# A change to a kernel

A Trainium2 kernel in raw Bass. Each change is traced through the code before it is run; then its result is given, and at the end why.

## The inputs

From the reference program:

~~~python
D_MODEL = 1024
BATCH = 1
SEQ = 256
DEPTH = 2
HEAD_DIM = 64
ROPE_THETA = 500000.0
ROT_DIM = HEAD_DIM // 4
GRID_W = 64
EPS = 1e-6
NEG_INF = -1e30
QBLK = 128
A_HEADS = 3 * D_MODEL // (4 * HEAD_DIM)
A_WIDTH = A_HEADS * HEAD_DIM
A_PATTERNS = ((128, 1), (512, 4), (2048, 16))
B_GROUP_DIM = 64
B_GROUPS = D_MODEL // (4 * B_GROUP_DIM)
B_WIDTH = B_GROUPS * B_GROUP_DIM
B_CHUNK = 128
EVEN_IN = 3 * A_WIDTH + 2 * B_WIDTH
C_HEADS = D_MODEL // (2 * HEAD_DIM)
C_Q_RANK = D_MODEL // 4
C_KV_RANK = D_MODEL // 8
C_NOPE = HEAD_DIM
C_ROPE = HEAD_DIM // 2
C_V = HEAD_DIM
D_HEADS = D_MODEL // (2 * HEAD_DIM)
D_KV_HEADS = 2
D_GROUP = D_HEADS // D_KV_HEADS
D_THETA = 10000.0
ODD_IN = C_Q_RANK + C_KV_RANK + C_ROPE + (D_HEADS + 2 * D_KV_HEADS) * HEAD_DIM
N_EXPERTS = 16
EC_FACTOR = 2
EXPERT_FF = 512
N_Q_HEADS = 8
N_KV_HEADS = 2
GROUP = N_Q_HEADS // N_KV_HEADS
WINDOW = 128
ATTN_BLOCK = WINDOW
Q_WIDTH = N_Q_HEADS * HEAD_DIM
KV_WIDTH = N_KV_HEADS * HEAD_DIM
def setup_inputs(seed=0):
    out = dict(first_inputs(seed))
    for name, value in second_inputs(seed + 1).items():
        if name != "x":
            out[name + "_2"] = value
    return out
def setup_inputs(seed=0):
    import zlib
    import numpy as np
    out = dict(_drawn_inputs(seed))
    spreads = {}
    factors = {'even_gmlp_norm': 2.966,
     'even_b_spatial': 2.881,
     'odd_cq_norm': 8.0,
     'odd_ckv_norm': 8.0,
     'odd_dq_norm': 8.0,
     'odd_dk_norm': 8.0,
     'norm_ffn1_2': 4.677,
     'norm_mix_2': 3.495,
     'norm_ffn2_2': 5.541,
     'attn_sinks_2': 18.126,
     'conv_ln_g_2': 22.343,
     'conv_ln_b_2': 23.126,
     'gate_a_b_2': 51.319,
     'gate_x_b_2': 33.801,
     'norm_final_2': 22.141,
     'conv_b_b_2': 8.0,
     'lru_conv_b_2': 4.944,
     'rel_bias_2': 3.226}
    for name, (base, spread) in spreads.items():
        noise = np.random.default_rng([zlib.crc32(name.encode()), seed]).standard_normal(out[name].shape)
        drawn = base * np.exp(spread * noise) if base else spread * noise
        out[name] = jnp.asarray(drawn.astype(out[name].dtype))
    for name, factor in factors.items():
        out[name] = (out[name] * factor).astype(out[name].dtype)
    return out
~~~

## The kernel

This version passes the check below. Parts that the changes do not touch are left out, as marked.

~~~python
from contextlib import ExitStack
import concourse.bass as bass
import numpy as np
from concourse import mybir
F32 = mybir.dt.float32
F32R = mybir.dt.float32r
ACT = mybir.ActivationFunctionType
ALU = mybir.AluOpType
AX = mybir.AxisListType
P = 128
T = 256
NT = T // P
D = 1024
KD = D // P
SLOT = 4096
RING = 6
EPS, LN_EPS = 1e-6, 1e-5
OFF = -1e30
E, CAP = 16, 32
GRP = P // CAP
FF = 2816
FT = FF // P
UNITS = 3 * FT
UNIT = SLOT // 4
SPLIT = 4
HD = 64
A_HEADS, C_HEADS, G_HEADS, S_HEADS = 12, 8, 8, 8
# ... lines 28 to 34 left out
START, N_SLOTS = {}, 0
# ... lines 36 to 44 left out
    at, out = 0, {}
# ... lines 46 to 51 left out
SPAN = 512
def build(nc, stream, ahead, params, consts, buckets, final_rows, x_in, out):
    ctx = ExitStack()
    with ctx:
        def sb(name, shape, dt=F32):
            return ctx.enter_context(nc.sbuf_tensor(name, shape, dt))
        def sem(name):
            return ctx.enter_context(nc.semaphore(name))
# ... lines 60 to 62 left out
        xn = sb("xn", [P, NT, D])
# ... lines 64 to 71 left out
        stat = sb("stat", [P, 256])
        ones = sb("ones", [E, T])
        bank = [ctx.enter_context(nc.psum_tensor(f"bank{i}", [P, 512], F32)) for i in range(8)]
        spread = nc.dram_tensor("spread", [8, SPAN], F32)
# ... lines 76 to 81 left out
        W = work
# ... lines 83 to 94 left out
        act_hi, act_lo = part("act_hi", work_base, 3072, [2, T]), part("act_lo", work_base, 3584, [2, T])
        unit_hi, unit_lo = part("unit_hi", work_base, 5632, [SPLIT, UNIT]), part("unit_lo", work_base, 9728, [SPLIT, UNIT])
        few_hi, few_lo = part("few_hi", cat_base, 0, [2, UNIT]), part("few_lo", work_base, 12312, [2, UNIT])
# ... lines 98 to 102 left out
        x_loaded = sem("x_loaded")
        slot_in = [sem(f"slot_in{i}") for i in range(RING)]
# ... lines 105 to 112 stand in the diff
        turned = sem("turned")
        turn_out = [sem("turn_out_act"), sem("turn_out_dve")]
        turn_src = sem("turn_src")
        proj_done = [sem("proj0_done"), sem("proj1_done")]
        proj_free = [sem("proj0_free"), sem("proj1_free")]
# ... lines 118 to 143 left out
        scattered = sem("scattered")
        scatter_added = sem("scatter_added")
# ... lines 146 to 149 left out
        unit_used = sem("unit_used")
# ... lines 151 to 174 left out
        final_in = sem("final_in")
# ... lines 176 to 188 left out
        def step(eng, ins):
            ins.then_inc(dve_step, 1)
            dve_steps[0] += 1
            eng.wait_ge(dve_step, dve_steps[0])
# ... lines 193 to 279 left out
        pcur = region(12288, (T,))
        ybuf = region(12544, (D,))
# ... lines 282 to 293 left out
        TURNS, TURN_AT = [], {}
        for name, groups in (("n0", norm_groups(0)), ("a", A_GROUPS), ("cat_a", gated_group()), ("n1", norm_groups(1)),
                             ("n2", norm_groups(2)), ("c1", C1_GROUPS), ("c2", C2_GROUPS), ("c3", C3_GROUPS),
                             ("n3", norm_groups(3)), ("n4", norm_groups(4)), ("n5", norm_groups(5)),
                             ("s1", S1_GROUPS), ("cat_s", cat_groups(2)), ("n6", norm_groups(6)),
                             ("n7", norm_groups(7)), ("n8", norm_groups(8)), ("n9", norm_groups(9))):
            TURN_AT[name] = (len(TURNS), len(TURNS) + len(groups))
            TURNS += groups
        SPLIT_TURNS = ("n0", "cat_a", "n2", "n4", "cat_s", "n6", "n7", "n9")
        TURN_DONE, totals = [], {}
        for name, (first, end) in TURN_AT.items():
# ... lines 305 to 308 left out
        def turn_pe(pe, name, lo=0, hi=None):
            first, end = TURN_AT[name]
            for g in range(first + lo, end if hi is None else first + hi):
                if g >= 4:
                    pe.wait_ge(*TURN_DONE[g - 4])
                for src, at, rows, cols in TURNS[g][0]:
                    out = bank[g % 4][0:rows, at:at + cols]
                    if name == "s1" and g == end - 1:
                        last = nc.tensor.matmul(out, src, flip, start=True, stop=True)
                    else:
                        last = nc.tensor.transpose(out, src, ident)
                last.then_inc(turned, 1)
        def turn_evac(eng, which, name):
            for g in range(*TURN_AT[name]):
# ... lines 323 to 325 left out
                for dst, (rows, at, n), gain in TURNS[g][1]:
                    src = bank[g % 4][0:rows, at:at + n]
# ... lines 328 to 335 left out
        def split_evac(eng, which, name, j):
# ... lines 337 to 341 left out
            low = cat_lo if name.startswith("cat") else norm_lo
            for kk in range(2):
                k = 2 * j + kk
                src, high = bank[g % 4][:, kk * T:(kk + 1) * T], hT_hi[:, k, :]
# ... lines 346 to 354 left out
        def turns_out(eng, name):
            first, end = TURN_AT[name]
# ... lines 357 to 362 left out
        def down_unit(f):
            return min(3 * f + 4, UNITS - 1)
        PASS = 8
        PASS_UNITS = 3 * PASS
        STAGE_UNITS = {"a_in": 24, "a_out": 8, "c_in": 12, "c_out": 8, "ffn0": UNITS, "s_out": 8, "ffn1": UNITS,
                       "ffn2": UNITS, "r_out": 8, "ffn3": UNITS}
        def slot_end(name, u):
# ... lines 370 to 375 stand in the diff
            LOW_BASE[name] = sum(low_count(i, STAGE_UNITS[i] - 1) for i in LOW_BASE)
        def raw_unit(name, u):
            return slot(START[name] + u // 4)[:, (u % 4) * UNIT:(u % 4 + 1) * UNIT]
# ... lines 379 to 392 stand in the diff
            n = START[name] + u // 4
            v.wait_ge(hi_done, UNIT_BASE[name] + u + 1 + PASS_UNITS * it)
            low = nc.vector.tensor_tensor(low_buf(name, u), raw_unit(name, u), high_buf(name, u).bitcast(F32),
                                          ALU.subtract)
            low.then_inc(slot_used[n % RING] if slot_end(name, u) else lo_done, 1)
        def high_ready(pe, name, u, it=0):
            pe.wait_ge(hi_done, UNIT_BASE[name] + u + 1 + PASS_UNITS * it)
# ... lines 400 to 405 left out
        PROJ, PROJ_AT = [], {}
        SPLIT_PROJ = {"a_in": "n0", "a_out": "cat_a", "c_in": "n2", "c_out": "cat_c", "s_out": "cat_s", "r_out": None}
        TURNED_FROM = {"cat_a": 3, "cat_c": 4, "cat_s": 2}
        def left_ready(pe, name, j):
# ... lines 410 to 414 left out
            else:
                pe.wait_ge(*TURN_DONE[TURN_AT[turns][0] + j - TURNED_FROM.get(turns, 0)])
        def plain(n, width, last=True):
# ... lines 418 to 422 left out
        def stage(name, items):
# ... lines 424 to 439 left out
        def split_stage(m):
            for name in SPLIT_PROJ:
                first, end = PROJ_AT[name]
# ... lines 443 to 448 left out
        def freed(m, t):
            return sum(1 for i in range(m + 1) if i not in UNCOUNTED and not (i in LAST_ADDS and (t == 1 or split_stage(i)[0] in TAILS)))
# ... lines 451 to 464 left out
        def split_proj_pe(pe, name, after=None):
            first, end = PROJ_AT[name]
            left_lo = norm_lo if name in ("a_in", "c_in") else cat_lo
            for m in range(first, end):
# ... lines 469 to 492 left out
                for j in range(4):
# ... lines 494 to 511 left out
                    mm.then_inc(unit_used, 1)
                    if after is not None:
                        after(m - first, j)
        def split_proj(eng, which, name, dst=None, midway=None, after=None, among=None, evac=None):
# ... lines 516 to 537 left out
        def proj_out(eng, m, t):
            if split_stage(m):
                name, c = split_stage(m)
                eng.wait_ge(unit_used, UNIT_BASE[name] + 4 * c + 4)
# ... lines 542 to 546 left out
        def proj_copy_one(eng, m, t, dst, scalar=None):
            proj_out(eng, m, t)
            src = proj_bank(m, t)[:, 0:PROJ[m][4]]
            if len(dst.shape) == 3:
                src = src.rearrange("p (h c) -> p h c", h=dst.shape[1])
            if t == 0 or scalar:
                nc.scalar.activation(dst, src, ACT.Copy).then_inc(proj_free[t], 1)
            else:
                nc.vector.tensor_copy(dst, src).then_inc(proj_free[t], 1)
        def proj_copy(eng, name, t, dst):
            first, end = PROJ_AT[name]
            for m in range(first, end):
                proj_copy_one(eng, m, t, dst(m - first))
        def projected(eng, name):
            m = PROJ_AT[name][1] - 1
            eng.wait_ge(proj_free[0], freed(m, 0))
            eng.wait_ge(proj_free[1], freed(m, 1))
        def residual_add(v, name):
            first, end = PROJ_AT[name]
            for m in range(first, end):
# ... lines 567 to 636 stand in the diff
        HEADS = {
            "a": [(qkA[h // 2][half_rows(h), :], qkA[6 + h // 2][half_rows(h), :],
# ... lines 639 to 652 left out
        def pair_stat(g, what):
            at = 20 * (g % 3) + 4 * ("top", "sums", "sink", "sink_exp", "rsum").index(what)
# ... lines 655 to 675 left out
        def weigh_pe(pe, name, i):
            g, heads = PAIR_AT[name] + i, HEADS[name][2 * i:2 * i + 2]
            ge(pe, cat_low, g - 1)
            for s in range(NT):
                for hh in range(2):
                    if s == 0:
                        pe.wait_ge(probsT_done, 2 * g + hh + 1)
                    at = hh * NT * T + s * T
                    mm = nc.tensor.matmul(bank[2 + g % 2][64 * hh:64 * hh + 64, 0:T], heads[hh][2](s),
                                          PROBS_T[name][:, g % 2, at:at + T], start=(s == 0), stop=(s == NT - 1),
                                          skip_group_check=True)
# ... lines 687 to 799 left out
        def rope(v, items, half, signal=None, at=TMP, scratch=W):
# ... lines 801 to 843 left out
                nc.vector.tensor_tensor(gate_v, gate_v, pc("gmlp").unsqueeze(1).to_broadcast([P, NT, 256]),
                                        ALU.mult).then_inc(gating_in, 1)
# ... lines 846 to 908 left out
        C_IN = PROJ_AT["c_in"][0]
# ... lines 910 to 1052 left out
        def moe_pe(pe, l, n0):
# ... lines 1054 to 1079 left out
            def group(g, first):
                seen = 4 * l + g
                later = 0 if first else 32 * (g - 1)
                for e in range(GRP):
# ... lines 1084 to 1096 left out
                    for half, n in enumerate((na, nb)):
                        w = weights(half, n).rearrange("p (k m c) -> p k m c", k=4, m=2)
                        for kk in range(4):
                            for j in range(4):
                                mm = nc.tensor.matmul(bank[4 + e % 2][32 * j:32 * j + 32, 0:256],
# ... lines 1102 to 1104 left out
                                                      skip_group_check=True)
# ... lines 1106 to 1109 left out
                    pe.wait_ge(expert_act, 4 * seen + e + 1)
                    nc.tensor.transpose(bank[6][:, 0:P], act_e[:, e % 2, :], ident).then_inc(expert_turned, 1)
                    pe.wait_ge(expert_actT, 4 * seen + e + 1)
                    w = weights(2, nd).rearrange("p (j c) -> p j c", j=4)
                    if e >= 1:
                        pe.wait_ge(y_out[0], 4 * seen + e)
                        pe.wait_ge(y_out[1], 4 * seen + e)
                    for j in range(4):
                        for i in range(4):
                            mm = nc.tensor.matmul(bank[7][32 * i:32 * i + 32, 0:256],
                                                  actT_e[:, e % 2, j * CAP:(j + 1) * CAP],
                                                  w[:, j, i * 256:(i + 1) * 256], start=(j == 0), stop=(j == 3),
                                                  skip_group_check=True)
# ... lines 1123 to 1127 left out
                if first:
                    pe.wait_ge(route_act, a + 2)
# ... lines 1130 to 1140 stand in the diff
                pe.wait_ge(scatter_added, 4 * l + g)
                gather_pe(pe, lambda t: pick_g[:, t, :])
                pe.wait_ge(hcur_out[0], 4 * l + 1 + g)
                pe.wait_ge(hcur_out[1], 4 * l + 1 + g)
                group(g, False)
        def hcur_act(act, l, q, g=0):
            act.wait_ge(gathered, 8 * l + 1 + 2 * g)
            for k in range(4):
                last = nc.scalar.activation(hcur[:, k, :], bank[0][:, k * P:(k + 1) * P], ACT.Copy,
                                            scale=gains[:, q, k:k + 1])
            last.then_inc(hcur_out[0], 1)
        def moe_act(act, l, n0):
# ... lines 1153 to 1160 left out
            def others():
                act.wait_ge(route_pe, s + 4)
                nc.scalar.activation(pcur, bank[0][:, 0:T], ACT.Copy)
                nc.scalar.activation(putT[:, 1, :], bank[0][:, T:2 * T], ACT.Copy).then_inc(route_act, 1)
            def group(g, first):
                seen = 4 * l + g
                for e in range(GRP):
                    nd = moe_slots(n0, e, first)[2]
                    act.wait_ge(expert_gu, 4 * seen + e + 1)
                    nc.scalar.activation(silu_e[:, e % 2, :], bank[4 + e % 2][:, 0:P], ACT.Silu).then_inc(expert_silu, 1)
                    if e == 0:
                        act.wait_ge(scattered, seen + 1)
                    if first and e == 2:
                        act.wait_ge(ahead_used, AHEAD * (l + 1))
                    else:
                        act.wait_ge(slot_used[nd % RING], nd // RING + 1 + (0 if first else 2 * (g - 1)))
                    for i in range(2):
                        last = nc.scalar.activation(ybuf[32 * e:32 * e + 32, i * 256:(i + 1) * 256],
                                                    bank[7][32 * i:32 * i + 32, 0:256], ACT.Copy)
                    last.then_inc(y_out[0], 1)
                    if first and e == 1:
                        others()
                    if first and e == 2 and l == 1:
                        act.dma_start(W[:, 0:D], bass.AP(tensor=final_rows.tensor, offset=0, ap=[[0, P], [1, D]]))\
                           .then_inc(final_in, 16)
# ... lines 1186 to 1189 left out
        def hcur_dve(v, l, q, g=0):
            v.wait_ge(gathered, 8 * l + 2 + 2 * g)
            for k in range(4, KD):
                last = nc.vector.tensor_scalar(hcur[:, k, :], bank[1][:, (k - 4) * P:(k - 3) * P], gains[:, q, k:k + 1],
                                               None, ALU.mult)
            last.then_inc(hcur_out[1], 1)
        def moe_dve(v, l, n0):
# ... lines 1197 to 1207 left out
            src, dst = scan_a, scan_b
            for _ in range(CAP // 8):
                step(v, nc.vector.max(top8, src))
                step(v, nc.vector.match_replace(dst, top8, src, -1.0))
                src, dst = dst, src
# ... lines 1213 to 1215 left out
            nc.vector.tensor_scalar(placed, placed, -1.0, None, ALU.add).then_inc(route_dve, 1)
# ... lines 1217 to 1225 left out
            for t in range(NT):
                last = nc.vector.tensor_tensor(pickg[:, t, :].rearrange("p (e c) -> p e c", e=E),
                                               pick[:, t, :].rearrange("p (e c) -> p e c", e=E),
                                               aff[:, t, :].unsqueeze(2).to_broadcast([P, E, CAP]), ALU.mult)
            last.then_inc(route_dve, 1)
            def others():
# ... lines 1232 to 1238 stand in the diff
                    v.wait_ge(expert_silu, 4 * seen + e + 1)
                    nc.vector.tensor_tensor(act_e[:, e % 2, :], silu_e[:, e % 2, :], bank[4 + e % 2][:, P:2 * P],
                                            ALU.mult).then_inc(expert_act, 1)
                    v.wait_ge(expert_turned, 4 * seen + e + 1)
                    nc.vector.tensor_copy(actT_e[:, e % 2, :], bank[6][:, 0:P]).then_inc(expert_actT, 1)
                    if e == 0:
                        v.wait_ge(scattered, seen + 1)
                    if first and e == 2:
                        v.wait_ge(ahead_used, AHEAD * (l + 1))
                    else:
                        v.wait_ge(slot_used[nd % RING], nd // RING + 1 + (0 if first else 2 * (g - 1)))
                    for i in range(2, 4):
                        last = nc.vector.tensor_copy(ybuf[32 * e:32 * e + 32, i * 256:(i + 1) * 256],
                                                     bank[7][32 * i:32 * i + 32, 0:256])
# ... lines 1253 to 1268 stand in the diff
            with pool.Fori(1, E // GRP) as g:
                pool.wait_ge(scattered, 4 * l + g + 1)
# ... lines 1271 to 1284 stand in the diff
                        pe.wait_ge(*TURN_DONE[turns + k // 2])
                    nc.tensor.matmul(out, high[:, k, :], hT_hi[:, k, :], start=(k == 0), stop=False)
                    nc.tensor.matmul(out, high[:, k, :], norm_lo[:, k, :], start=False, stop=False)
                low_ready(pe, name, u, it)
                for k in range(KD):
                    mm = nc.tensor.matmul(out, low[:, k, :], hT_hi[:, k, :], start=False, stop=(k == KD - 1))
                mm.then_inc(unit_used, 1)
            def gate_up(f, it=0):
                if f >= 4:
                    pe.wait_ge(ffn_act, base + f - 3 + PASS * it)
                hidden(f, gate_unit(f), 0, it)
# ... lines 1296 to 1326 stand in the diff
            gate_up(1)
            down(0)
            with pe.Fori(0, 2) as it:
# ... lines 1330 to 1336 left out
        def ffn_act_engine(act, i):
            base, name = FT * i, f"ffn{i}"
            def tile(f, it=0):
# ... lines 1340 to 1343 left out
                act.wait_ge(unit_used, UNIT_BASE[name] + up_unit(f) + 1 + PASS_UNITS * it)
# ... lines 1345 to 1356 left out
        def ffn_dve(v, i):
            base, name = FT * i, f"ffn{i}"
            def tile(f, it=0):
# ... lines 1360 to 1364 left out
                if f >= 2:
                    v.wait_ge(unit_used, UNIT_BASE[name] + down_unit(f - 2) + 1 + PASS_UNITS * it)
                up = bank[4 + f % 4][:, T:2 * T]
                nc.vector.tensor_tensor(act_f[:, f % 2, :], silu_f[:, f % 2, :], up, ALU.mult).then_inc(ffn_product, 1)
                nc.vector.tensor_tensor(act_hi[:, f % 2, :], silu_f[:, f % 2, :], up, ALU.mult).then_inc(ffn_product, 1)
# ... lines 1370 to 1376 left out
            with v.Fori(0, 2) as it:
                for f in range(2, 2 + PASS):
# ... lines 1379 to 1393 stand in the diff
        def tap_parts(c, j):
            return glu[:, c, j:j + T], conv_s[c], convw[:, c, j:j + 1]
        def s_mix_pe(pe):
            n0 = START["s_in"]
            places = [(n0, 0, P), (n0, 2 * P, 3 * P), (n0 + 1, 0, P), (n0 + 1, 2 * P, 3 * P)]
            for c, (n, av, ag) in enumerate(places):
# ... lines 1400 to 1439 left out
        def s_mix_act(act):
            n0 = START["s_in"]
# ... lines 1442 to 1462 left out
            nc.scalar.activation(vS[:, :, :].rearrange("p a b -> p (a b)"), bank[7][:, 0:T], ACT.Copy).then_inc(v_out, 1)
            turn_evac(act, 0, "s1")
            attend_act(act, "s")
            def conv_silu():
# ... lines 1467 to 1474 left out
                for j in (2, 3):
                    act.wait_ge(silu_done, j - 1)
                    nc.scalar.activation(hT_hi[:, 2 * j:2 * j + 2, :], silu_s[:, 2 * j - 4:2 * j - 2, :],
                                         ACT.Copy).then_inc(turn_hi, 1)
            split_proj(act, 0, "s_out", midway=conv_silu)
        def s_mix_dve(v):
            v.wait_ge(x_ready, 4)
# ... lines 1482 to 1501 left out
            nc.vector.scalar_tensor_tensor(spread_sb, bank[0][0:8, :], HD ** 0.5, off_mask, ALU.mult,
                                           ALU.add).then_inc(spread_ready, 1)
# ... lines 1504 to 1516 left out
            taps(112, 114)
            turn_evac(v, 1, "s1")
# ... lines 1519 to 1524 stand in the diff
            for t in range(NT):
                last = nc.vector.bn_stats(stat[:, 136 + 6 * t:142 + 6 * t], conv_bank[t][:, :])
            step(v, last)
            for t in range(NT):
                last = nc.vector.bn_aggr(stat[:, 148 + 2 * t:150 + 2 * t], stat[:, 136 + 6 * t:142 + 6 * t])
            step(v, last)
            nc.vector.tensor_scalar(stat[:, 80:84], stat[:, 148:152], LN_EPS, None, ALU.add).then_inc(power_in, 1)
            v.wait_ge(power_out, POWERS["ln"] + 1)
# ... lines 1533 to 1544 left out
        def r_mix_pe(pe):
            n0 = START["r_in"]
# ... lines 1547 to 1621 left out
        def r_mix_dve(v):
# ... lines 1623 to 1644 left out
            for g in range(4):
# ... lines 1646 to 1652 left out
                for i in range(2 * LW):
                    j, k = i // 2, 2 * g + i % 2
                    src = pad_r[:, k, j:j + T]
# ... lines 1656 to 1672 left out
            nc.vector.scalar_tensor_tensor(tnh, spare, 1.0, tnh, ALU.add, ALU.mult).then_inc(rec_dve, 1)
# ... lines 1674 to 1691 left out
            split_low(v, "r_out", 1)
# ... lines 1693 to 1695 left out
            output_low(2)
# ... lines 1697 to 1702 stand in the diff
        def _(sp):
# ... lines 1704 to 1726 left out
            def load_ahead(l):
                sp.wait_ge(x_ready, l + 1)
# ... lines 1729 to 1732 left out
            marks = [START["moe0"] + RING, START["moe1"] + RING]
            refills(RING, marks[0])
            load_ahead(0)
# ... lines 1736 to 1742 stand in the diff
        @block.scalar
        def _(act):
            def norm(p, q):
                norm_act(act, p, f"n{q}")
                if f"n{q}" not in SPLIT_TURNS:
                    turn_evac(act, 0, f"n{q}")
# ... lines 1749 to 1751 left out
            norm(1, 1)
            moe_act(act, 0, START["moe0"])
            norm(2, 2)
# ... lines 1755 to 1762 stand in the diff
            act.dma_start(off_mask, buckets[32:40, :]).then_inc(bucket_in, 16)
            norm(6, 5)
            s_mix_act(act)
            norm(7, 6)
            ffn_act_engine(act, 1)
            norm(8, 7)
            ffn_act_engine(act, 2)
            norm(9, 8)
            r_mix_act(act)
            r_gates_act(act)
            act.wait_ge(*X_SOURCE[10])
            act.dma_start(W[:, 0:D], bass.AP(tensor=final_rows.tensor, offset=D, ap=[[0, P], [1, D]]))\
               .then_inc(final_in, 16)
            norm(10, 9)
            ffn_act_engine(act, 3)
            norm_act(act, 11)
        @block.vector
        def _(v):
            nc.vector.memset(ones[:, :], 1.0).then_inc(scattered, 1)
            norm_dve(v, 0, 0)
            v.wait_ge(const_in, 32)
            a_mix_dve(v)
            norm_dve(v, 1, 1)
            moe_dve(v, 0, START["moe0"])
            norm_dve(v, 2, 2)
# ... lines 1788 to 1795 stand in the diff
            norm_dve(v, 7, 6)
            ffn_dve(v, 1)
            norm_dve(v, 8, 7)
            ffn_dve(v, 2)
            norm_dve(v, 9, 8)
# ... lines 1801 to 1817 stand in the diff
            norm_pe(pe, 0)
            a_mix_pe(pe)
            norm_pe(pe, 1)
            moe_pe(pe, 0, START["moe0"])
# ... lines 1822 to 1837 left out
def rope_table(pos, width, theta):
    half = width // 2
# ... lines 1840 to 1843 left out
def constant_columns():
# ... lines 1845 to 1851 left out
    count = sum(((gap % d == 0) & (np.abs(gap) // d <= w // (2 * d))).astype(np.int64)
# ... lines 1853 to 1897 left out
        w, at = s[n].reshape(P, KD, 512), 0
# ... lines 1899 to 1967 left out
~~~

## The check

Each version is built for the chip and then run in the instruction-level simulator with its race detector on. The run must end, and the outputs must be finite and agree with the reference within bounds. A version can fail by a data race, a semaphore race, a deadlock, NaN or inf, wrong values, a read of memory that it has not written, or a refusal by the build. The simulator fills memory that was never written with NaN and refuses most reads of bytes that still belong to an earlier tile. The race detector takes semaphore waits and drains, with what follows from them, as order. Queue order serves between TensorE's matmuls and transposes, except in the row-tile case below; on another engine it does not order a compute instruction's write after an earlier compute instruction's read, whatever the distance. It also counts as data races, when nothing orders them, two engines on one PSUM bank and 32-partition quadrant, reads included; two matmuls from different row tiles of one tiling mode into one bank and quadrant; and two Pool instructions in which different Q7 cores both read or both write the same 16 partitions, the cores being counted from each operand's start partition. A wait on an engine's compute instruction covers its earlier compute instructions. Most reads of SBUF or PSUM bytes last written under another tensor's name are refused, padding included.

## Change 1, to the kernel above

~~~diff
--- before.py
+++ after.py
@@ -105,8 +105,11 @@
         slot_used = [sem(f"slot_used{i}") for i in range(RING)]
         x_ready = sem("x_ready")
         x_half = sem("x_half")
+        x_part = sem("x_part")
         tail_done = sem("tail_done")
-        sq_done = sem("sq_done")
+        scatter_part = sem("scatter_part")
+        z_done = sem("z_done")
+        sq_act, sq_dve = sem("sq_act"), sem("sq_dve")
         power_in = sem("power_in")
         power_out = sem("power_out")
         xn_done = [sem("xn0_done"), sem("xn1_done")]
@@ -370,6 +373,7 @@
             return u % 4 == 3 or u == STAGE_UNITS[name] - 1
         def low_count(name, u):
             return sum(1 for i in range(u + 1) if not slot_end(name, i))
+        FOLLOWS_UNITS = ("ffn1", "ffn2", "ffn3")
         UNIT_BASE, LOW_BASE = {}, {}
         for name in STAGE_UNITS:
             UNIT_BASE[name] = sum(STAGE_UNITS[i] for i in UNIT_BASE)
@@ -379,14 +383,14 @@
         def depth(name):
             return 2 if name == "r_out" else SPLIT
         def high_buf(name, u):
-            return (few_hi if name == "r_out" else unit_hi)[:, u % depth(name), :]
+            return few_hi[:, u % 2, :] if name == "r_out" else unit_hi[:, (UNIT_BASE[name] + u) % SPLIT, :]
         def low_buf(name, u):
-            return (few_lo if name == "r_out" else unit_lo)[:, u % depth(name), :]
+            return few_lo[:, u % 2, :] if name == "r_out" else unit_lo[:, (UNIT_BASE[name] + u) % SPLIT, :]
         def split_high(act, name, u, it=0):
             n = START[name] + u // 4
             if u % 4 == 0:
                 act.wait_ge(slot_in[n % RING], 16 * (n // RING + 1) + 16 * it)
-            if u >= depth(name):
+            if u >= depth(name) or name in FOLLOWS_UNITS:
                 act.wait_ge(unit_used, UNIT_BASE[name] + u - depth(name) + 1 + PASS_UNITS * it)
             nc.scalar.activation(high_buf(name, u), raw_unit(name, u), ACT.Copy).then_inc(hi_done, 1)
         def split_low(v, name, u, it=0):
@@ -567,70 +571,159 @@
                 for t in range(NT):
                     early = m == end - 1 and t == 0 and name in TAILS
                     if early:
-                        v.wait_ge(tail_done, TAILS.index(name) + 1)
+                        v.wait_ge(tail_done, TAIL_AT[name])
                     else:
                         proj_out(v, m, t)
                     xs = x[:, t, (m - first) * 512:(m - first + 1) * 512]
                     add = nc.vector.tensor_tensor(xs, proj_bank(m, t)[:, :], xs, ALU.add)
                     if early:
-                        add.then_inc(x_half, 1)
+                        add.then_inc(x_part, 1)
                     else:
                         add.then_inc(x_ready if m == end - 1 and t == 1 else proj_free[t], 1)
         X_SOURCE = [(x_loaded, 16), (x_ready, 1), (scatter_added, 4), (x_ready, 2), (scatter_added, 8), (x_ready, 3),
                     (x_ready, 4), (x_ready, 5), (x_ready, 6), (x_ready, 7), (x_ready, 8), (x_ready, 9)]
         TAILS = ["a_out", "c_out", "ffn0", "s_out", "ffn1", "ffn2", "ffn3"]
-        X_HALF = {1: 1, 3: 2, 6: 3, 7: 4, 8: 5, 9: 6, 11: 7}
+        PARTS, TAIL_AT, count, tails = {}, {}, 0, 0
+        for p, name in ((1, "a_out"), (2, "moe0"), (3, "c_out"), (4, "moe1"), (6, "ffn0"), (7, "s_out"), (8, "ffn1"),
+                        (9, "ffn2"), (10, "r_out"), (11, "ffn3")):
+            if name.endswith("_out"):
+                first, end = PROJ_AT[name]
+                PARTS[p] = [(proj_free[0], freed(first, 0)), (proj_free[1], freed(first, 1))]
+                if name in TAILS:
+                    count, tails = count + 1, tails + 1
+                    PARTS[p].append((x_part, count))
+                    TAIL_AT[name] = tails
+                else:
+                    PARTS[p].append((proj_free[0], freed(end - 1, 0)))
+            else:
+                count += 12 if name.startswith("moe") else 3
+                PARTS[p] = [(x_part, count - 2), (x_part, count - 1), (x_part, count)]
+                if name.startswith("ffn"):
+                    TAIL_AT[name] = tails + 1
+                    tails += 3
+        PARTS[0] = [X_SOURCE[0]] * 3
         POWERS = {name: i for i, name in enumerate(
-            ["n0", "gmlp", "n1", "n2", "latents", "heads_q", "heads_k", "n3", "f0", "n4", "n5", "ln", "n6", "n7", "n8", "n9", "f1"])}
-        SS, MS, RS = 64, 66, 68
+            ["n0", "gmlp", "n1", "n2", "latents", "heads_q", "heads_k", "n3", "f0", "n5", "ln", "n6", "n7", "n8", "n9", "f1"])}
+        SS, MS, RS = 64, 68, 70
+        HALVES = [(0, slice(0, 512)), (1, slice(0, 512)), (0, slice(512, 1024)), (1, slice(512, 1024))]
+        SQUARES = [(3 * p, p) if p < 5 else (3 * p + 1, p - 1) for p in range(12)]
         STAGE_AFTER = {"n2": "c_in", "n4": "ffn0", "n6": "ffn1", "n7": "ffn2", "n9": "ffn3"}
         EARLY = 2
         def norm_act(act, p, name=None):
-            act.wait_ge(*((x_half, X_HALF[p]) if p in X_HALF else X_SOURCE[p]))
-            squares = W[:, 13824:13824 + D]
-            nc.scalar.activation(squares, x[:, 0, :], ACT.Square, accum_out=stat[:, SS:SS + 1]).then_inc(sq_done, 1)
-            if name in STAGE_AFTER:
-                act.wait_ge(*X_SOURCE[p])
+            scratch = W[:, 0:1024] if p == 10 else W[:, 13824:14848]
+            if STAGE_AFTER.get(name) in FOLLOWS_UNITS:
                 for u in range(EARLY):
                     split_high(act, STAGE_AFTER[name], u)
+            for i in range(3):
+                t, cols = HALVES[i]
+                act.wait_ge(*PARTS[p][i])
+                if i == 2:
+                    act.wait_ge(sq_act, SQUARES[p][0] + 1)
+                nc.scalar.activation(scratch[:, 512 * (i % 2):512 * (i % 2) + 512], x[:, t, cols], ACT.Square, scale=D ** -0.5,
+                                     accum_out=stat[:, SS + i:SS + i + 1]).then_inc(sq_act, 1)
+            if STAGE_AFTER.get(name) not in (None, *FOLLOWS_UNITS):
+                act.wait_ge(*X_SOURCE[p])
+                split_high(act, STAGE_AFTER[name], 0)
             if name is not None:
                 act.wait_ge(power_out, POWERS[name] + 1)
-                nc.scalar.activation(xn[:, 0, :], x[:, 0, :], ACT.Copy, scale=stat[:, RS:RS + 1]).then_inc(xn_done[0], 1)
+                xn_act(act, RS)
+                if STAGE_AFTER.get(name) not in (None, *FOLLOWS_UNITS):
+                    split_high(act, STAGE_AFTER[name], 1)
+        def xn_act(act, at, src=None):
+            for half in range(2):
+                cols = slice(512 * half, 512 * half + 512)
+                nc.scalar.activation(xn[:, 0, cols], (x[:, 0, :] if src is None else src)[:, cols], ACT.Copy,
+                                     scale=stat[:, at:at + 1]).then_inc(xn_done[0], 1)
+        def xn_dve(v, at, src=None):
+            for half in range(2):
+                cols = slice(512 * half, 512 * half + 512)
+                nc.vector.tensor_scalar(xn[:, 1, cols], (x[:, 1, :] if src is None else src)[:, cols],
+                                        stat[:, at + 1:at + 2], None, ALU.mult).then_inc(xn_done[1], 1)
         def power_pool(pool, name, src, dst, w):
             pool.wait_ge(power_in, POWERS[name] + 1)
             nc.gpsimd.tensor_tensor(stat[:, dst:dst + w], stat[:, src:src + w], cc("half")[:, 0:w],
                                     ALU.pow).then_inc(power_out, 1)
         def norm_root(v, p, name):
             v.wait_ge(*X_SOURCE[p])
-            nc.vector.tensor_tensor_reduce(xn[:, 1, :], x[:, 1, :], x[:, 1, :], 1.0, 0.0, ALU.mult, ALU.add,
-                                           stat[:, SS + 1:SS + 2]).then_inc(sq_done, 1)
-            v.wait_ge(sq_done, 2 * (p + 1))
-            nc.vector.tensor_scalar(stat[:, MS:MS + 2], stat[:, SS:SS + 2], 1.0 / D, EPS, ALU.mult,
-                                    ALU.add).then_inc(power_in, 1)
+            nc.vector.tensor_tensor_reduce(xn[:, 1, 512:1024], x[:, 1, 512:1024], x[:, 1, 512:1024], 1.0 / D, 0.0,
+                                           ALU.mult, ALU.add, stat[:, SS + 3:SS + 4]).then_inc(sq_dve, 1)
+            v.wait_ge(sq_act, SQUARES[p][0] + 3)
+            v.wait_ge(sq_dve, SQUARES[p][1] + 1)
+            nc.vector.scalar_tensor_tensor(stat[:, MS:MS + 2], stat[:, SS:SS + 2], EPS, stat[:, SS + 2:SS + 4], ALU.add,
+                                           ALU.add).then_inc(power_in, 1)
             v.wait_ge(power_out, POWERS[name] + 1)
         def norm_dve(v, p, q):
+            stage = STAGE_AFTER.get(f"n{q}")
             norm_root(v, p, f"n{q}")
-            nc.vector.tensor_scalar(xn[:, 1, :], x[:, 1, :], stat[:, RS + 1:RS + 2], None, ALU.mult).then_inc(xn_done[1], 1)
-            if f"n{q}" in STAGE_AFTER:
+            xn_dve(v, RS)
+            if stage is not None and stage not in FOLLOWS_UNITS:
                 for u in range(EARLY):
-                    split_low(v, STAGE_AFTER[f"n{q}"], u)
+                    split_low(v, stage, u)
             if f"n{q}" not in SPLIT_TURNS:
                 turn_evac(v, 1, f"n{q}")
+        def ahead_low(v, stage):
+            for u in range(EARLY):
+                split_low(v, stage, u)
+        zs = [W[:, 1024:2048], W[:, 4096:5120]]
+        ZX, ZZ, ZM, ZR = 80, 84, 88, 104
+        def double_norm_act(act):
+            scratch = [W[:, 13824:14336], W[:, 14336:14848]]
+            order = [("x", 0), ("z", 0), ("x", 1), ("z", 1), ("x", 2), ("z", 2), ("x", 3)]
+            for n, (what, i) in enumerate(order):
+                t, cols = HALVES[i]
+                if what == "x":
+                    act.wait_ge(*(PARTS[4][i] if i < 3 else X_SOURCE[4]))
+                    src, at = x[:, t, cols], ZX + i
+                else:
+                    act.wait_ge(z_done, i + 1)
+                    src, at = zs[t][:, cols], ZZ + i
+                if n >= 2:
+                    act.wait_ge(sq_act, SQUARES[4][0] + n - 1)
+                nc.scalar.activation(scratch[n % 2], src, ACT.Square, scale=D ** -0.5,
+                                     accum_out=stat[:, at:at + 1]).then_inc(sq_act, 1)
+            split_high(act, "ffn0", 0)
+            act.wait_ge(power_out, POWERS["f0"] + 1)
+            xn_act(act, ZR + 2, zs[0])
+            split_high(act, "ffn0", 1)
+        def weighted_part(v, i):
+            t, cols = HALVES[i]
+            if i == 0:
+                v.wait_ge(final_in, 16)
+            nc.vector.tensor_tensor(zs[t][:, cols], x[:, t, cols], W[:, cols], ALU.mult).then_inc(z_done, 1)
+        def double_norm_dve(v):
+            v.wait_ge(scatter_added, 8)
+            v.wait_ge(z_done, 4)
+            nc.vector.tensor_tensor_reduce(xn[:, 1, 512:1024], zs[1][:, 512:1024], zs[1][:, 512:1024], 1.0 / D, 0.0,
+                                           ALU.mult, ALU.add, stat[:, ZZ + 3:ZZ + 4]).then_inc(sq_dve, 1)
+            v.wait_ge(sq_act, SQUARES[4][0] + 7)
+            v.wait_ge(sq_dve, SQUARES[4][1] + 1)
+            nc.vector.scalar_tensor_tensor(stat[:, ZM:ZM + 2], stat[:, ZX:ZX + 2], EPS, stat[:, ZX + 2:ZX + 4], ALU.add,
+                                           ALU.add)
+            step(v, nc.vector.tensor_tensor(stat[:, ZM + 2:ZM + 4], stat[:, ZZ:ZZ + 2], stat[:, ZZ + 2:ZZ + 4], ALU.add))
+            nc.vector.scalar_tensor_tensor(stat[:, ZM + 2:ZM + 4], stat[:, ZM:ZM + 2], EPS, stat[:, ZM + 2:ZM + 4], ALU.mult,
+                                           ALU.add).then_inc(power_in, 1)
+            v.wait_ge(power_out, POWERS["f0"] + 1)
+            xn_dve(v, ZR + 2, zs[1])
+            for u in range(EARLY):
+                split_low(v, "ffn0", u)
+        def restore_pool(pool):
+            pool.wait_ge(power_out, POWERS["f0"] + 1)
+            for t in range(NT):
+                last = nc.gpsimd.tensor_scalar(x[:, t, :], zs[t], stat[:, ZR + t:ZR + t + 1], None, ALU.mult)
+            last.then_inc(x_ready, 1)
         def norm_pe(pe, q):
-            pe.wait_ge(xn_done[0], q + 1)
-            pe.wait_ge(xn_done[1], q + 1)
-            turn_pe(pe, f"n{q}")
+            for half in range(2):
+                pe.wait_ge(xn_done[0], 2 * q + half + 1)
+                pe.wait_ge(xn_done[1], 2 * q + half + 1)
+                turn_pe(pe, f"n{q}", 2 * half, 2 * half + 2)
             if f"n{q}" not in SPLIT_TURNS:
                 turns_out(pe, f"n{q}")
-        def final_norm(v, p, i):
-            norm_root(v, p, f"f{i}")
-            v.wait_ge(final_in, 16 * (i + 1))
+        def final_norm(v):
+            norm_root(v, 11, "f1")
+            v.wait_ge(final_in, 32)
             for t in range(NT):
-                last = nc.vector.scalar_tensor_tensor(x[:, t, :], x[:, t, :], stat[:, RS + t:RS + t + 1],
-                                                      W[:, 0:D], ALU.mult, ALU.mult)
-                if i == 1 and t == 0:
-                    last.then_inc(x_half, 1)
-            last.then_inc(x_ready, 1)
+                nc.vector.scalar_tensor_tensor(x[:, t, :], x[:, t, :], stat[:, RS + t:RS + t + 1], W[:, 0:D], ALU.mult,
+                                               ALU.mult).then_inc(x_ready if t else x_half, 1)
         def half_rows(h):
             return slice(64 * (h % 2), 64 * (h % 2) + 64)
         band = cc("band")
@@ -1130,11 +1223,11 @@
                     pe.wait_ge(route_dve, d + 6)
                 pe.wait_ge(y_out[0], 4 * seen + 4)
                 pe.wait_ge(y_out[1], 4 * seen + 4)
-                for t in range(NT):
-                    for half in range(2):
-                        mm = nc.tensor.matmul(bank[2 * t + half][:, :], pcur[:, t * P:(t + 1) * P],
-                                              ybuf[:, half * 512:(half + 1) * 512], start=True, stop=True)
-                mm.then_inc(scattered, 1)
+                for i in range(4):
+                    half, t = divmod(i, 2)
+                    mm = nc.tensor.matmul(bank[2 * t + half][:, :], pcur[:, t * P:(t + 1) * P],
+                                          ybuf[:, half * 512:(half + 1) * 512], start=True, stop=True)
+                    mm.then_inc(scattered if i == 3 else scatter_part, 1)
             group(0, True)
             with pe.Fori(1, E // GRP) as g:
                 pe.wait_ge(staged, 3 * l + g)
@@ -1232,7 +1325,7 @@
                 v.wait_ge(route_pe, s + 5)
                 nc.vector.tensor_copy(putT[:, 2:4, :].rearrange("p a b -> p (a b)"),
                                       bank[1][:, :]).then_inc(route_dve, 1)
-            def group(g, first):
+            def group(g, first, weighted=False):
                 seen = 4 * l + g
                 for e in range(GRP):
                     nd = moe_slots(n0, e, first)[2]
@@ -1253,16 +1346,24 @@
                     last.then_inc(y_out[1], 1)
                     if first and e == 1:
                         others()
-                v.wait_ge(scattered, seen + 2)
-                for t in range(NT):
-                    for half in range(2):
-                        xs = x[:, t, half * 512:(half + 1) * 512]
-                        last = nc.vector.tensor_tensor(xs, bank[2 * t + half][:, :], xs, ALU.add)
-                last.then_inc(scatter_added, 1)
+                for i in range(4):
+                    t, cols = HALVES[i]
+                    if i == 3:
+                        v.wait_ge(scattered, seen + 2)
+                    else:
+                        v.wait_ge(scatter_part, 12 * l + 1 + i + 3 * g)
+                    xs = x[:, t, cols]
+                    nc.vector.tensor_tensor(xs, bank[2 * t + i // 2][:, :], xs,
+                                            ALU.add).then_inc(scatter_added if i == 3 else x_part, 1)
+                    if weighted and l == 1:
+                        weighted_part(v, i)
             group(0, True)
-            with v.Fori(1, E // GRP) as g:
+            with v.Fori(1, E // GRP - l) as g:
                 hcur_dve(v, l, q, g)
                 group(g, False)
+            if l == 1:
+                hcur_dve(v, l, q, E // GRP - 1)
+                group(E // GRP - 1, False, True)
         def moe_pool(pool, l):
             pool.wait_ge(route_act, 2 * l + 2)
             pool.wait_ge(route_dve, 6 * l + 6)
@@ -1271,14 +1372,15 @@
                 for t in range(NT):
                     nc.gpsimd.tensor_copy(pick_g[:, t, :], W[:, bass.ds(g * P + 8192 + 512 * t, P)])
                 nc.gpsimd.tensor_copy(pcur, W[:, bass.ds(g * T + 10240, T)]).then_inc(staged, 1)
+        NEXT_FFN = {"ffn1": "ffn2"}
         FFN_TURNS = {"ffn0": "n4", "ffn1": "n6", "ffn2": "n7", "ffn3": "n9"}
         def ffn_pe(pe, i):
             base, name = FT * i, f"ffn{i}"
             turns = TURN_AT[FFN_TURNS[name]][0]
             def hidden(f, u, at, it):
                 out = bank[4 + f % 4][:, at:at + T]
-                high = unit_hi[:, u % SPLIT, :].rearrange("p (k c) -> p k c", k=KD)
-                low = unit_lo[:, u % SPLIT, :].rearrange("p (k c) -> p k c", k=KD)
+                high = high_buf(name, u).rearrange("p (k c) -> p k c", k=KD)
+                low = low_buf(name, u).rearrange("p (k c) -> p k c", k=KD)
                 high_ready(pe, name, u, it)
                 for k in range(KD):
                     if u == 0 and k % 2 == 0:
@@ -1296,31 +1398,30 @@
                 hidden(f, up_unit(f), T, it)
             def down(f, it=0):
                 u = down_unit(f)
+                high, low = high_buf(name, u), low_buf(name, u)
                 high_ready(pe, name, u, it)
                 pe.wait_ge(ffn_act, base + f + 1 + PASS * it)
                 if f == FT - 1:
                     low_ready(pe, name, u, it)
-                    for j in range(4):
-                        t, half = j // 2, j % 2
-                        for left, right in ((act_hi, unit_hi), (act_lo, unit_hi), (act_hi, unit_lo)):
-                            mm = nc.tensor.matmul(bank[j][:, :], left[:, f % 2, t * P:(t + 1) * P],
-                                                  right[:, u % SPLIT, half * 512:(half + 1) * 512], start=False,
-                                                  stop=(right is unit_lo), skip_group_check=True)
-                        if j == 1:
-                            mm.then_inc(tail_done, 1)
-                    mm.then_inc(unit_used, 1)
+                    for i in range(4):
+                        half, t = divmod(i, 2)
+                        for left, right in ((act_hi, high), (act_lo, high), (act_hi, low)):
+                            mm = nc.tensor.matmul(bank[2 * t + half][:, :], left[:, f % 2, t * P:(t + 1) * P],
+                                                  right[:, half * 512:(half + 1) * 512], start=False,
+                                                  stop=(right is low), skip_group_check=True)
+                        mm.then_inc(unit_used if i == 3 else tail_done, 1)
                     return
                 for j in range(4):
                     t, half = j // 2, j % 2
                     for left in (act_hi, act_lo):
                         nc.tensor.matmul(bank[j][:, :], left[:, f % 2, t * P:(t + 1) * P],
-                                         unit_hi[:, u % SPLIT, half * 512:(half + 1) * 512],
+                                         high[:, half * 512:(half + 1) * 512],
                                          start=(f == 0 and left is act_hi), stop=False, skip_group_check=True)
                 low_ready(pe, name, u, it)
                 for j in range(4):
                     t, half = j // 2, j % 2
                     mm = nc.tensor.matmul(bank[j][:, :], act_hi[:, f % 2, t * P:(t + 1) * P],
-                                          unit_lo[:, u % SPLIT, half * 512:(half + 1) * 512], start=False,
+                                          low[:, half * 512:(half + 1) * 512], start=False,
                                           stop=False, skip_group_check=True)
                 mm.then_inc(unit_used, 1)
             gate_up(0)
@@ -1379,15 +1480,17 @@
                     tile(f, it)
             for f in range(2 + 2 * PASS, FT):
                 tile(f)
-            for t in range(NT):
-                if t == 0:
-                    v.wait_ge(tail_done, TAILS.index(name) + 1)
+            if NEXT_FFN.get(name):
+                ahead_low(v, NEXT_FFN[name])
+            for i in range(4):
+                t, cols = HALVES[i]
+                if i == 3:
+                    v.wait_ge(unit_used, UNIT_BASE[name] + UNITS)
                 else:
-                    v.wait_ge(unit_used, UNIT_BASE[name] + UNITS)
-                for half in range(2):
-                    xs = x[:, t, half * 512:(half + 1) * 512]
-                    last = nc.vector.scalar_tensor_tensor(xs, bank[2 * t + half][:, :], 0.5, xs, ALU.mult, ALU.add)
-                last.then_inc(x_ready if t else x_half, 1)
+                    v.wait_ge(tail_done, TAIL_AT[name] + i)
+                xs = x[:, t, cols]
+                nc.vector.scalar_tensor_tensor(xs, bank[2 * t + i // 2][:, :], 0.5, xs, ALU.mult,
+                                               ALU.add).then_inc(x_ready if i == 3 else x_part, 1)
         conv_bank = [bank[4], bank[6]]
         convw = pc("convw").rearrange("p (c j) -> p c j", c=4)
         TAPS = [(c, j) for c in range(4) for j in range(KW)]
@@ -1519,6 +1622,7 @@
             v.wait_ge(rows_in, 32)
             attend_dve(v, "s", lambda i: taps(114 + 5 * i, 119 + 5 * i) if i < 2 else None, norm_conv)
             split_proj(v, 1, "s_out", evac=conv_low)
+            ahead_low(v, "ffn1")
             residual_add(v, "s_out")
         def norm_conv(v):
             v.wait_ge(conv_turned, 1)
@@ -1697,6 +1801,7 @@
             output_low(3)
             for u in range(2, 8):
                 split_low(v, "r_out", u)
+            ahead_low(v, "ffn3")
             residual_add(v, "r_out")
         block = ctx.enter_context(nc.Block())
         @block.sync
@@ -1736,7 +1841,7 @@
             refills(marks[0], marks[1])
             load_ahead(1)
             refills(marks[1], N_SLOTS)
-            for t, (signal, value) in enumerate(((x_half, 8), (x_ready, 10))):
+            for t, (signal, value) in enumerate(((x_half, 1), (x_ready, 10))):
                 sp.wait_ge(signal, value)
                 sp.dma_start(out[t * P:(t + 1) * P, :], x[:, t, :]).then_inc(stored, 16)
             sp.wait_ge(stored, 16 * NT)
@@ -1755,8 +1860,7 @@
             c_mix_act(act)
             norm(3, 3)
             moe_act(act, 1, START["moe1"])
-            norm_act(act, 4)
-            norm(5, 4)
+            double_norm_act(act)
             ffn_act_engine(act, 0)
             act.wait_ge(*X_SOURCE[6])
             act.dma_start(onehot, buckets[0:32, :]).then_inc(bucket_in, 16)
@@ -1788,8 +1892,7 @@
             c_mix_dve(v)
             norm_dve(v, 3, 3)
             moe_dve(v, 1, START["moe1"])
-            final_norm(v, 4, 0)
-            norm_dve(v, 5, 4)
+            double_norm_dve(v)
             ffn_dve(v, 0)
             norm_dve(v, 6, 5)
             s_mix_dve(v)
@@ -1801,17 +1904,19 @@
             r_mix_dve(v)
             norm_dve(v, 10, 9)
             ffn_dve(v, 3)
-            final_norm(v, 11, 1)
+            final_norm(v)
         @block.gpsimd
         def _(pool):
             pool.wait_ge(const_in, 32)
             for name in POWERS:
-                src, dst, w = {"gmlp": (80, 104, 8), "latents": (80, 104, 4), "heads_q": (84, 108, 16), "heads_k": (100, 124, 4), "ln": (80, 104, 4)}.get(name, (MS, RS, 2))
+                src, dst, w = {"gmlp": (80, 104, 8), "latents": (80, 104, 4), "heads_q": (84, 108, 16), "heads_k": (100, 124, 4), "ln": (80, 104, 4), "f0": (ZM, ZR, 4)}.get(name, (MS, RS, 2))
                 power_pool(pool, name, src, dst, w)
                 if name == "n1":
                     moe_pool(pool, 0)
                 if name == "n3":
                     moe_pool(pool, 1)
+                if name == "f0":
+                    restore_pool(pool)
         @block.tensor
         def _(pe):
             pe.wait_ge(const_in, 32)
~~~

### Trace

1. Hunks in order.
- Semaphores: `x_part`, `scatter_part`, `z_done`, `sq_act`, `sq_dve` replace `sq_done`.
- `FOLLOWS_UNITS` is new. `high_buf`/`low_buf` now index by `(UNIT_BASE[name] + u) % SPLIT`, with `few_hi`/`few_lo` kept for r_out, and `split_high` waits on `unit_used` from u = 0 for ffn1–3.
- Norms: squares in halves, `PARTS`, `TAIL_AT`, `SQUARES`, `scratch`; `stat` columns SS 64, MS 68, RS 70. `double_norm_*` and `restore_pool` fuse the first final norm with n4 over `zs` = W[:,1024:2048] and W[:,4096:5120].
- MoE: the scatter is signalled by quarter; the last group of l = 1 is peeled.
- FFN: buffers through `high_buf`/`low_buf`, the tail by quarter.
- `ahead_low` is placed before the adds of s_out, ffn1 and r_out.
- The store waits for `x_half` 1; the engine programs and the Pool table for "f0" follow.

2. Unit bases. `STAGE_UNITS` with UNITS = 66 gives: a_in 0, a_out 24, c_in 32, c_out 44, ffn0 52, s_out 118, ffn1 126, ffn2 192, r_out 258, ffn3 266. Modulo 4: ffn0 is 0, s_out 2, ffn1 2, ffn2 0, ffn3 2. Within the Fori, PASS_UNITS = 24 is a multiple of 4, so slots repeat between trips. The PE reads through the same functions, so writer and reader agree.

3. `split_high` for ffn1, u = 0, waits for `unit_used` >= 126 - 4 + 1 = 123, so global units through 122 are used. The slot's earlier tenant is unit 122. That is exactly enough, and the low part inherits it through `hi_done`.

4. Squares counts. `SQUARES`: p = 0..3 start at 0, 3, 6, 9; p = 4 starts at 12 and `double_norm_act` adds 7, reaching 19; p = 6 starts at 3·6+1 = 19. On DVE p = 4 is the fifth increment (wait 5) and p = 6 has wait 6. p = 5 is no longer called. `xn_done` receives two increments per engine per norm, n4's from `double_norm`; `norm_pe` at q = 4 waits 9 and 10. The counts agree.

5. `x_part` counts. a_out gives 1; moe0 gives three quarters over four groups, 12, reaching 13; c_out 14; moe1 26; ffn0 29; s_out 30. `PARTS[2]` waits 11, 12, 13, the last group's quarters. On PE `scatter_part` yields 3 per group; DVE waits `12 * l + 1 + i + 3 * g`, for g = 0, i = 0: 1; g = 3, i = 2: 12. At l = 1 the peeled g = 3 yields 24. These match.

6. Tail counts. a_out is 1, c_out 2, ffn0 starts at 3 and covers 3–5, s_out 6, ffn1 7–9. `down` gives three `tail_done` increments and the fourth goes to `unit_used`. The DVE waits `TAIL_AT + i`, consistent for ffn stages. The tail signal of the split projections is in left-out lines.

7. The fused norm. The sum (Σx² + EPS)·EPS + Σz² is formed, whose power -1/2 is rz = r·r', since r = (ms+EPS)^-1/2. So `xn_act(act, ZR + 2, zs[0])` gives the doubly normalised rows, and `restore_pool` uses ZR to write z·r into x. One detail: `scalar_tensor_tensor` of ZM precedes the `step` on the sum, and the next instruction reads both; the step's wait covers earlier DVE instructions. `restore_pool` increments `x_ready` to 3, as `final_norm` did before. The formula holds.

8. `ahead_low` before the adds: can the waited `hi_done` always arrive? `split_low` has `v.wait_ge(hi_done, UNIT_BASE[name] + u + 1 + PASS_UNITS * it)`. For ffn1 the scalar program runs `s_mix_act(act)`, then `norm(7, 6)`, whose first act is the two `split_high` calls, before any wait on `PARTS`. They need only `unit_used` 123 and 124 and loaded slots. DVE gets its 127 and 128 and proceeds to the residual add.

9. ffn2: `ffn_act_engine(act, 1)` is followed by `norm(8, 7)`, again with `split_high` first. DVE waits in `ffn_dve` before its tail adds, and nothing in Act's path needs those adds. It can proceed.

10. ffn3. DVE ends `r_mix_dve` with `ahead_low(v, "ffn3")` and then `residual_add(v, "r_out")`. The first needs `hi_done` >= 266 + 0 + 1 = 267. All stages before ffn3 supply 266, so the 267th must be ffn3's own unit 0. That `split_high` sits in `norm_act(act, 10, "n9")`. In the scalar program, unchanged, the lines just before it are `act.wait_ge(*X_SOURCE[10])`, the `final_rows` DMA, then `norm(10, 9)`.

11. What is `X_SOURCE[10]`? Counting from index 0: `x_loaded`, `x_ready` 1, `scatter_added` 4, `x_ready` 2, `scatter_added` 8, `x_ready` 3, 4, 5, 6, 7, 8. So index 10 is `(x_ready, 8)`. The increments are a_out 1, c_out 2, restore 3, ffn0 4, s_out 5, ffn1 6, ffn2 7, r_out 8. The eighth comes from `add.then_inc(x_ready if m == end - 1 and t == 1 ...)` in `residual_add(v, "r_out")`, which DVE issues after `ahead_low`. The later count confirms it: ffn3 gives 9 and the final norm 10, the value the store waits for.

12. Thus Act waits for `x_ready` 8 from DVE, and DVE waits for `hi_done` 267 from Act. Could another instruction supply either? `hi_done` is raised by `split_high`; ffn3's later units come after the same wait. Before the change DVE did the residual add first and only afterwards `split_low` in `norm_dve`, so the same Act wait was harmless. No printed line breaks the cycle.

13. Remaining places. With p == 10 `scratch` is W[:, 0:1024], the destination of the `final_rows` DMA issued just before; Act's squares would write it with no wait on `final_in`. Also ffn3's units 0 and 1 take `unit_lo` slots 2 and 3, W offsets 11776–13824, which overlap `few_lo` at 12312–14360, still read for r_out's units 6 and 7 unless more than `unit_used` 264 is waited for. Both writes lie behind the blocked waits and are never reached.

14. Weighing: the mutual wait is certain on every schedule, and it stops the two engines before the step 13 overlaps can occur. Unseen lines leave some room for an earlier race, such as with the `zs` columns, but nothing printed shows one. The forecast is a deadlock between the Scalar and Vector engines at the end of r_out.

Verdict before the run: it deadlocks (chance of passing: 4 in 100).

### Result

The version failed with a data race.

~~~text
RaceCondition: Single-core race (core 0)
READ(x) without proper synchronization with prior op WRITE(x) which is DVE instruction #621, but this READ is only synchronized with DVE instructions through #620.
Prior Instruction I-2991 : DVE TensorTensor wait:S[scatter_part]>=22 out=[dt.float32@x_set:[[2048, 128], [1, 512]]] in=[dt.float32@bank0_set:[[512, 128], [1, 512]], dt.float32@x_set:[[2048, 128], [1, 512]]] op=AluOpType.add  update:S[x_part]++1
Current Instruction I-2993 : DVE TensorTensor wait:S[final_in]>=16 out=[dt.float32@work_set+1024:[[14848, 128], [1, 512]]] in=[dt.float32@x_set:[[2048, 128], [1, 512]], dt.float32@work_set:[[14848, 128], [1, 512]]] op=AluOpType.mult  update:S[z_done]++1
~~~

## Trying a fix

The add that waits for `scatter_part` 22 = 12 + 1 + 0 + 9 is quarter 0 of the peeled group, and raises `x_part` to 24. `weighted_part(v, 0)`, set off by this change, reads that `x` quarter after waiting only for `final_in`, and Vector queue order does not cover it. Each product needs its add's own count: `PARTS[4][i]`, then `X_SOURCE[4]`. The wait belongs there, where the read is. Three further faults: steps 10 to 12's mutual wait needs the `final_rows` DMA after `norm(10, 9)`, which also orders its W columns; `few_lo` needs `unit_used` 266 before ffn3's low parts; and ffn0's adds show no printed wait for Pool's restored `x`, likely another race, so they need `x_ready` 3.

~~~diff
--- before.py
+++ after.py
@@ -663,4 +663,6 @@
                 turn_evac(v, 1, f"n{q}")
         def ahead_low(v, stage):
+            if stage == "ffn3":
+                v.wait_ge(unit_used, UNIT_BASE[stage])
             for u in range(EARLY):
                 split_low(v, stage, u)
@@ -690,4 +692,5 @@
             if i == 0:
                 v.wait_ge(final_in, 16)
+            v.wait_ge(*(PARTS[4][i] if i < 3 else X_SOURCE[4]))
             nc.vector.tensor_tensor(zs[t][:, cols], x[:, t, cols], W[:, cols], ALU.mult).then_inc(z_done, 1)
         def double_norm_dve(v):
@@ -1483,4 +1486,6 @@
             if NEXT_FFN.get(name):
                 ahead_low(v, NEXT_FFN[name])
+            if name == "ffn0":
+                v.wait_ge(*X_SOURCE[5])
             for i in range(4):
                 t, cols = HALVES[i]
@@ -1875,8 +1880,8 @@
             r_mix_act(act)
             r_gates_act(act)
+            norm(10, 9)
             act.wait_ge(*X_SOURCE[10])
             act.dma_start(W[:, 0:D], bass.AP(tensor=final_rows.tensor, offset=D, ap=[[0, P], [1, D]]))\
                .then_inc(final_in, 16)
-            norm(10, 9)
             ffn_act_engine(act, 3)
             norm_act(act, 11)
~~~

The four product waits take counts 24, 25, 26 of `x_part` and 8 of `scatter_added`, each raised just before by the same engine, so they cannot block. After the move, ffn3's high parts depend on `unit_used` 263 and 264 only, and the wait for 266 needs no residual add. Pool gives `x_ready` 3 independently. The risk is in left-out lines: other tenants of the W columns of `zs` and of the early ffn3 buffers may still race. Chance of passing: 62 in 100.

The patched version passed the check.

The run bears out the patch as a whole; no hunk was run alone, nor on a chip. It cures the printed fault and keeps the early ffn3 splits. It gives up the `final_rows` DMA ahead of `norm(10, 9)` and makes `ahead_low` wait for r_out's last unit. "depend on `unit_used` 263 and 264 only" is false: unit 0 also waits for `slot_in`. That the 266 wait "needs no residual add" rests on left-out PE lines.

## Why change 1 failed

The deciding rule is the check's: among compute instructions queue order serves only between TensorE's matmuls and transposes, except in the row-tile case, so a Vector instruction that reads what an earlier Vector compute instruction wrote needs a semaphore wait or a drain that orders the two. Before the change `final_norm(v, 4, 0)` read these rows, and its `norm_root` first waited for `X_SOURCE[4]`, which is `scatter_added` 8.

A chip could be harmed. The Trainium skill's page on VectorE says the DRAIN does not make a same-engine read-after-write safe, with stale columns measured on trn2 when the next operation copies the tail of a tile just written. The `final_in` wait is on a DMA that does not follow the add, so it does not order the two.

The trace in hindsight. No step visited `weighted_part`. Step 5 counted the peeled group's increments and stopped at "These match"; step 14 then said "nothing printed shows one". Neither looked for a wait between the quarter's add and the multiply that reads its result, though both stand in printed lines that run before those of steps 10 to 12.

Those steps' cycle follows from the printed lines, but the run stopped earlier, so it was never seen. The patched version no longer has it. Its `final_rows` DMA follows `norm(10, 9)`, whose `power_out` wait comes after all three Act squares, so step 13's overlap with `scratch` is gone too. Step 13's other overlap, with `few_lo`, is closed by the wait for `unit_used` 266.

Step 7 noted that `restore_pool` raises `x_ready` to 3 but not that no printed wait ordered its writes of `x` before ffn0's tail adds. Before the change `norm_dve(v, 5, 4)` waited for `X_SOURCE[5]`, but that call is gone. This is a likely second race that no run showed.

To carry over. When a change fuses a consumer onto a Vector instruction that has just written its input, check that something orders the two: a wait on the producer's own increment, on that of a later compute instruction of its engine, or on one that itself follows such a wait, or else a drain. A wait for something that does not follow the producer, such as the DMA behind `final_in`, does not order them.
